# A change to a kernel

A Trainium2 kernel in raw Bass. Each change is traced through the code before it is run; then its result is given, and at the end why.

## The inputs

From the reference program:

~~~python
D_MODEL = 1024
BATCH = 1
SEQ = 256
DEPTH = 1
FOX_HEADS = 8
FOX_HEAD_DIM = 128
FOX_WIDTH = FOX_HEADS * FOX_HEAD_DIM
FOX_BLOCK = 128
GDN_HEADS = 8
GDN_HEAD_K = 128
GDN_HEAD_V = 128
GDN_K_WIDTH = GDN_HEADS * GDN_HEAD_K
GDN_V_WIDTH = GDN_HEADS * GDN_HEAD_V
GDN_CONV = 4
GDN_CONV_CH = 2 * GDN_K_WIDTH + GDN_V_WIDTH
GDN_CHUNK = 64
D_FF = 2816
FFN_CONV = 3
EPS = 1e-6
IN_SIZES = (FOX_WIDTH, FOX_WIDTH, FOX_WIDTH, FOX_HEADS,
            GDN_K_WIDTH, GDN_K_WIDTH, GDN_V_WIDTH, GDN_HEADS, GDN_HEADS, GDN_V_WIDTH,
            D_MODEL, D_MODEL)
D_IN = sum(IN_SIZES)
GRID_W = 64
NA_WIDTH = D_MODEL // 2
NA_HEADS = 8
NA_HEAD_DIM = NA_WIDTH // NA_HEADS
WIN_ROWS_MAX = 8
WIN_COLS = 16
POOL_WIDTH = D_MODEL - NA_WIDTH
POOL_WINDOWS = (2, 4, 8, 16)
POOL_GROUPS = len(POOL_WINDOWS)
POOL_GROUP_DIM = POOL_WIDTH // POOL_GROUPS
MIX_WIDTH = NA_WIDTH + POOL_WIDTH
IN_WIDTH = 3 * NA_WIDTH + POOL_WIDTH
D_FF_2 = -(-8 * D_MODEL // (3 * 256)) * 256
def setup_inputs(seed=0):
    out = dict(first_inputs(seed))
    for name, value in second_inputs(seed + 1).items():
        if name != "x":
            out[name + "_2"] = value
    return out
def setup_inputs(seed=0):
    import zlib
    import numpy as np
    out = dict(_drawn_inputs(seed))
    spreads = {}
    factors = {'gdn_norm': 2.929,
     'norm1_g_2': 4.546,
     'q_norm_g_2': 8.0,
     'k_norm_g_2': 8.0,
     'rpb_2': 19.992,
     'pool_scale_2': 5.232,
     'norm2_g_2': 12.524}
    for name, (base, spread) in spreads.items():
        noise = np.random.default_rng([zlib.crc32(name.encode()), seed]).standard_normal(out[name].shape)
        drawn = base * np.exp(spread * noise) if base else spread * noise
        out[name] = __import__('jax').numpy.asarray(drawn.astype(out[name].dtype))
    for name, factor in factors.items():
        out[name] = (out[name] * factor).astype(out[name].dtype)
    return out
~~~

## The kernel

This version passes the check below. Parts that the changes do not touch are left out, as marked.

~~~python
from contextlib import ExitStack
import numpy as np
import concourse.bass as bass
from concourse import mybir
F32 = mybir.dt.float32
F32R = mybir.dt.float32r
ALU = mybir.AluOpType
ACT = mybir.ActivationFunctionType
AX = mybir.AxisListType
P = 128
T = 256
TT = T // P
D = 1024
KD = D // P
HEADS = 8
# ... lines 16 to 25 left out
GRID = 64
GRID_ROWS = T // GRID
WIN_COLS = 16
# ... lines 29 to 35 left out
SIZES = (D, D, D, HEADS, D, D, D, HEADS, HEADS, D, D, D)
C_FQ, C_FK, C_FV, C_FF, C_GQ, C_GK, C_GV, C_GA, C_GB, C_GZ, C_GF, C_GG = (sum(SIZES[:i]) for i in range(12))
SMALL = 3 * HEADS
# ... lines 39 to 45 left out
N_PARAMS = _at
# ... lines 47 to 52 left out
N_CONSTS = _at
# ... lines 54 to 67 left out
    for kind, j in CONV_ORDER:
# ... lines 69 to 71 left out
        for kind, c0 in (("fq", C_FQ), ("fk", C_FK), ("fv", C_FV)):
            add((kind, j), "mix", kind != "fv", "w_in", 0, KD, c0 + j * PW)
    for kind, x, w, c0 in (("gate_f", "mix", "w_in", C_GF), ("branch_f", "yf", "w_branch_fox", 0),
                           ("gate_g", "mix", "w_in", C_GG), ("branch_g", "yg", "w_branch_gdn", 0)):
# ... lines 76 to 88 left out
    for kind, j, c in (("qk2", 0, 0), ("qk2", 1, 1), ("u2", 0, 6), ("v2", 0, 4)):
# ... lines 90 to 103 left out
PLAN = panels()
# ... lines 105 to 108 left out
END = {PLAN[i][0]: n + 1 for n, (i, _, _) in enumerate(HALVES)}
LAST_HALF = {i: n for n, (i, _, _) in enumerate(HALVES)}
FIRST_HALF = {p[0]: min(n for n, (i, _, _) in enumerate(HALVES) if PLAN[i][0] == p[0]) for p in PLAN}
# ... lines 112 to 141 left out
def build(nc, a, out, scratch_a, scratch_x, scratch_c):
    ctx = ExitStack()
    with ctx:
        def sem(name):
            return ctx.enter_context(nc.semaphore(name))
        BASE, UNIT = 16512, 8192
        def at(name, shape, unit, dt=F32, skip=0):
            return nc.alloc_sbuf_tensor_at(name, shape, dt, offset=BASE + int(unit * UNIT) + skip)[:]
# ... lines 150 to 176 left out
        U0 = at("U0", [P, HEADS, DH], 20)
        U1 = at("U1", [P, HEADS, DH], 20.5)
        nwT = at("nwT", [P, HEADS, P], 11)
        S1 = at("S1", [P, HEADS, DH], 11.5)
        o_tok = at("o_tok", [P, UNITS, DH], 14)
        qfT = at("qfT", [P, HEADS, T], 21)
        kfT = at("kfT", [P, HEADS, T], 22)
        yfh = at("yf_hi", [P, HEADS, T], 21, F32R)
        yfl = at("yf_lo", [P, HEADS, T], 22, F32R)
        vf = at("vf", [P, TT, D], 23)
        gz = at("gz", [P, TT, D], 24)
        gate_f = at("gate_f", [P, KD, T], 0)
        gate_g = at("gate_g", [P, KD, T], 18)
        ygh = at("yg_hi", [P, HEADS, T], 17, F32R)
        ygl = at("yg_lo", [P, HEADS, T], 19, F32R)
        h = at("h", [P, TT, D], 24)
        yh, yl = at("y_hi", [P, KD, T], 12, F32R), at("y_lo", [P, KD, T], 13, F32R)
# ... lines 194 to 200 left out
        qk2 = at("qk2", [P, 2, TT, 2, PW], 17)
        v2, u2 = at("v2", [P, TT, NA_W], 18), at("u2", [P, TT, NA_W], 18.5)
        q2T = at("q2T", [P, 4, T], 19)
        k2T = at("k2T", [P, 4, T], 19.5)
        bias2 = at("bias2", [P, HEADS, TT, T], 20)
        band = at("band", [P, 4, TT, T], 22)
# ... lines 207 to 209 left out
        sq2 = at("sq2", [P, TT, 2, PW], 23.5)
        mixh, mixl = at("mix_hi", [P, KD, T], 11, F32R), at("mix_lo", [P, KD, T], 12, F32R)
        na_p = [at(f"na_p{i}", [P, TT, T], 13, skip=2048 * i) for i in range(4)]
        na_pT = [at(f"na_pT{i}", [P, TT, T], 14, skip=2048 * i) for i in range(4)]
# ... lines 214 to 223 left out
        cst = small("constants", [P, N_CONSTS])
        prm = small("params", [P, N_PARAMS])
        st = small("stats", [P, 160])
# ... lines 227 to 229 left out
        wsm = at("small_raw", [P, KD, SMALL], 15)
        wsmh = at("small_hi", [P, KD, SMALL], 15, F32R, skip=1024)
        wsml = at("small_lo", [P, KD, SMALL], 15, F32R, skip=2048)
        row_nc = at("minus_c_rows", [HEADS, T], 0, skip=1024)
# ... lines 234 to 239 stand in the diff
        def C(name):
            lo, hi = CONSTS[name]
            return cst[:, lo:hi]
        def PR(name):
            lo, hi = PARAMS[name]
# ... lines 245 to 251 stand in the diff
        gsm = gts[:, 0:48].rearrange("p (t c) -> p t c", t=2)
        gateT = gts[0:SMALL, 264:264 + T]
        z = gts[:, 48:80].rearrange("p (t c) -> p t c", t=2)
# ... lines 255 to 260 left out
        beta_u = st[:, 16:32]
        gc_u = st[:, 32:48]
        egc_u = st[:, 48:64]
        kdec_s = st[:, 64:72]
        ss_k, ss_q = st[:, 88:104], st[:, 104:120]
        nst = st[:, 48:48 + 32].rearrange("p (h c) -> p h c", c=4)
        def col2(i):
            return slice(i * PW, (i + 1) * PW)
        def wide(i):
            return slice(i * WIDE, (i + 1) * WIDE)
        def four_units(b):
            return slice(4 * b, 4 * b + 4)
        def fox_stats(hh):
            return st[:, 128 + 4 * hh:130 + 4 * hh], st[:, 130 + 4 * hh:132 + 4 * hh]
# ... lines 275 to 288 left out
        def qk_sums(j):
            return st[:, 16 * (1 + j):16 * (2 + j)]
        def fconv(s, j, c, back):
            w = PARAMS["fconv"][0] + (s * KF + 2 * j + c) * 3 + 2 - back
            return prm[:, w:w + 1]
        def gconv(p, c, back):
# ... lines 295 to 301 stand in the diff
        s_hi, s_lo, s_half = sem("half_hi_split"), sem("half_lo_split"), sem("half_multiplied")
        s_filled = [sem(f"bank_filled{i}") for i in range(8)]
        s_emptied = [sem(f"bank_emptied{i}") for i in range(8)]
        s_minus_half, s_zeros = sem("minus_half_set"), sem("zeros_set")
        s_sq_act, s_sq_dve = sem("row_squares_by_act"), sem("row_squares_by_dve")
# ... lines 307 to 313 stand in the diff
        s_copied = sem("conv_product_copied")
        s_gz_tanh = sem("gz_tanh")
        s_sm_hi, s_sm_lo = sem("small_hi_split"), sem("small_lo_split")
# ... lines 317 to 389 left out
        weights = {"w_in": a["w_in"][0], "w_branch_fox": a["w_branch_fox"][0], "w_branch_gdn": a["w_branch_gdn"][0],
# ... lines 391 to 393 left out
        def w_rows(w, k0, kt, c0, n):
            return w[k0 * P:(k0 + kt) * P, c0:c0 + n].rearrange("(k p) c -> p k c", p=P)
        def panel_view(flat, how, k0, kt):
            n = WIDE if how == "wide" else PW
# ... lines 398 to 401 left out
        X_OF = {"mix": (xhi, xlo), "ffn": (xhi, xlo), "norm1": (xhi, xlo), "norm2": (xhi, xlo), "yf": (yfh, yfl),
                "yg": (ygh, ygl), "y": (yh, yl), "act": (acth, actl), "act2": (acth, actl), "na": (mixh, mixl),
                "pooled": (mixh, mixl)}
        def x_ready(x, kx):
            j = kx // 2
            if x in ("mix", "ffn", "norm1", "norm2"):
# ... lines 408 to 421 left out
        def tensor_program(e):
            def mm(o, l, r, start=True, stop=True):
                return e.matmul(o, l, r, start=start, stop=stop, skip_group_check=True)
            waited = set()
            def gemm(n):
                i, k0, kt = HALVES[n - 1]
                key, x, how, _, kp, _, _, _ = PLAN[i]
                first, last = n - 1 == FIRST_HALF[key], n == END[key]
                targets = [(*key, 0), (*key, 1)] if how == "wide" else [key]
                if first:
# ... lines 432 to 438 left out
                for j in range(2):
                    js = slice(j * P, (j + 1) * P)
                    o = bank_of(targets[j]) if how == "wide" else bank_of(key)[:, j * 256:(j + 1) * 256]
                    begin = first and (how == "wide" or j == 0)
                    for k in range(kt):
# ... lines 444 to 447 left out
                        for m, (xx, ww) in enumerate(((xh, hi), (xl, hi), (xh, lo))):
                            l, r = (ww[:, k, js], xx[:, kx, :]) if how == "fm" else (xx[:, kx, js], ww[:, k, :])
                            i_ = mm(o, l, r, begin and k == 0 and m == 0, last and k == kt - 1 and m == 2)
                    if how == "wide" and last and j == 0:
                        i_.then_inc(will_fill(targets[0]), 1)
                i_.then_inc(s_half, 1)
            def turn_x(x, j):
                key = ("turn", x, j)
                b3 = pairs(side(key))
                for s, v in room(key):
                    e.wait_ge(s, v)
# ... lines 459 to 465 stand in the diff
                bank = side(key)
                for s, v in room(key):
                    e.wait_ge(s, v)
                e.wait_ge(s_rms, order)
                for m in range(TT):
                    i_ = mm(bank[:, m * P:(m + 1) * P], rsq[:, m:m + 1].broadcast_to([P, P]), ident)
                i_.then_inc(will_fill(key), 1)
            def conv_turn(c):
# ... lines 474 to 479 left out
                for f in range(2):
                    for t in range(TT):
                        i_ = e.transpose(b4[:, 2 * f + t, :], tmp[:, f, t * P:(t + 1) * P], ident)
                i_.then_inc(will_fill(key), 1)
            def gates_pe(stage):
# ... lines 485 to 488 left out
                if stage == 0:
                    e.wait_ge(s_sm_lo, 1)
                    for k in range(KD):
                        for m, (xx, ww) in enumerate(((xhi, wsmh), (xlo, wsmh), (xhi, wsml))):
                            i_ = mm(bank[0:SMALL, 0:T], ww[:, k, :], xx[:, k, :], k == 0 and m == 0,
                                    k == KD - 1 and m == 2)
                if stage == 1:
                    e.wait_ge(*emptied(("gates", 0)))
                    for m in range(TT):
                        i_ = e.transpose(bank[:, m * SMALL:(m + 1) * SMALL], gateT[:, m * P:(m + 1) * P],
                                         ident[0:SMALL, 0:SMALL])
                lg0, lg1 = lg[:, 0, :], lg[:, 1, :]
                if stage == 2:
                    e.wait_ge(s_consts, 16)
                    e.wait_ge(s_gv, GV_LG)
                    mm(bank[:, 0:8], upper, lg0[:, 8:16])
                    mm(bank[:, 8:16], upper, lg1[:, 8:16])
                    i_ = mm(bank[:, 16:24], ones, lg0[:, 8:16])
                if stage == 3:
                    for b0, c0 in ((0, 0), (256, 8)):
                        mm(bank[0:8, b0:b0 + 128], lg0[:, c0:c0 + 8], upper)
                        if c0 == 0:
                            mm(bank[0:8, b0 + 128:b0 + 256], lg0[:, 0:8], ones, True, False)
                        i_ = mm(bank[0:8, b0 + 128:b0 + 256], lg1[:, c0:c0 + 8], upper, c0 != 0, True)
                i_.then_inc(will_fill(key), 1)
            def turn_units(name, src, b):
# ... lines 515 to 518 left out
                for u in range(4):
                    i_ = e.transpose(b4[:, u, :], src[:, 4 * b + u, :], ident)
# ... lines 521 to 617 left out
            def fox_scores(hh):
# ... lines 619 to 625 left out
                mm(bank[:, P:3 * P], qfT[:, hh, P:T], kfT[:, hh, :]).then_inc(will_fill(key), 1)
# ... lines 627 to 635 left out
            def fox_values(hh):
# ... lines 637 to 645 left out
                mm(bank[:, P:T], vf[:, 1, vs], pT[:, 2 * P:3 * P], False, True).then_inc(will_fill(key), 1)
            def qk_turn(j, s_):
                key = ("qk_turn", j, s_)
                b3 = pairs(side(key))
# ... lines 650 to 656 left out
            def na_scores(hh):
                key = ("na_s", hh)
                b3 = pairs(side(key))
# ... lines 660 to 664 left out
                for m in range(TT):
                    i_ = mm(b3[:, m, :], q2T[p0:p0 + NA_DIM, hh // 2, m * P:(m + 1) * P],
                            k2T[p0:p0 + NA_DIM, hh // 2, :])
                i_.then_inc(will_fill(key), 1)
            def na_turn(hh):
# ... lines 670 to 674 left out
                for k in range(2):
                    for m in range(TT):
                        i_ = e.transpose(c3[:, k, m * P:(m + 1) * P], na_p[hh % 4][:, m, k * P:(k + 1) * P], ident)
                i_.then_inc(will_fill(key), 1)
            def na_values(hh):
# ... lines 680 to 688 left out
                for m in range(TT):
                    e.wait_ge(*emptied(("v2", 0, m)))
                hs = slice(hh * NA_DIM, (hh + 1) * NA_DIM)
                for k in range(2):
                    i_ = mm(bank[p0:p0 + NA_DIM, 0:T], v2[:, k, hs], na_pT[hh % 4][:, k, :],
# ... lines 694 to 698 left out
            def pool_mean(g):
# ... lines 700 to 703 left out
                for m in range(TT):
# ... lines 705 to 707 left out
                for m, to in enumerate((slice(0, P + POOL_REACH), slice(P - POOL_REACH, T))):
                    i_ = mm(bank[:, to], u2[:, m, gs], band[:, g, m, to], m == 0, m == 1)
                i_.then_inc(will_fill(key), 1)
            def pool_out(g):
# ... lines 712 to 716 left out
                e.wait_ge(s_wpool, 16)
                mm(bank[:, 0:T], wpool[:, g, :], poolT[:, g, :]).then_inc(will_fill(key), 1)
            e.wait_ge(s_ident, 16)
# ... lines 720 to 731 stand in the diff
                    conv_turn(CONV_AT[n - 5])
                if n == 40:
                    e.wait_ge(s_kn, 2)
# ... lines 735 to 790 left out
                for x, kind in (("ffn", "out"), ("norm1", "down"), ("norm2", "out2")):
# ... lines 792 to 815 left out
        def scalar_program(e):
            def copy(o, i_, scale=1.0):
                return e.activation(o, i_, ACT.Copy, scale=scale)
            def split(n):
                if n > STEPS:
                    return
                i, k0, kt = HALVES[n - 1]
                e.wait_ge(s_raw[i % 3], LANDED[i])
                if n > 4:
                    e.wait_ge(s_half, n - 4)
                how = PLAN[i][2]
                copy(panel_view(whi[(n - 1) % 4], how, 0, kt), panel_view(raw[i % 3], how, k0, kt)).then_inc(s_hi, 1)
            def row_squares(sums, src, order):
                if order > 1:
                    e.wait_ge(s_sq_act, order - 1)
                e.activation(norm_junk[0][:, 0:src.shape[-1]], src[:, 0, :], ACT.Square,
                             accum_out=sums).then_inc(s_sq_act, 1)
            def turn_x(x, j, gain):
                b3 = pairs(bank_of(("turn", x, j)))
                e.wait_ge(*filled(("turn", x, j)))
                for k in range(2):
                    f = 2 * j + k
                    i_ = copy(xhi[:, f, :], b3[:, k, :], gain[:, f:f + 1])
                i_.then_inc(s_xhi, 1)
            def row_factor(x):
                e.wait_ge(*filled(("row", x)))
                copy(norm_row, bank_of(("row", x))[:, 0:T]).then_inc(empties(("row", x)), 1)
# ... lines 843 to 846 left out
            def conv_copy(c):
                p = CONVS[c]
                b3 = pairs(bank_of(p))
# ... lines 850 to 881 left out
            def turned(name, dst, b):
                e.wait_ge(*filled((name, b)))
                copy(dst[:, four_units(b), :], units(bank_of((name, b)))).then_inc(empties((name, b)), 1)
            def level_px(lv):
# ... lines 886 to 891 left out
                copy(columns(PX, lv, 1, 0)[lower], src).then_inc(empties(key), 1)
            def four(name, b, dst, scale=1.0):
                e.wait_ge(*filled((name, b)))
                copy(dst, units(bank_of((name, b))), scale).then_inc(empties((name, b)), 1)
# ... lines 896 to 902 left out
            def fox_turned(hh):
# ... lines 904 to 906 left out
                copy(fox_pT[hh % 2], bank_of(("fox_t", hh))[:, 0:3 * P]).then_inc(empties(("fox_t", hh)), 1)
            def fox_hi(hh):
                e.wait_ge(*filled(("fox_y", hh)))
                copy(yfh[:, hh, :], bank_of(("fox_y", hh))[:, 0:T]).then_inc(s_yf_hi, 1)
            def fox_project(kind, j):
                e.wait_ge(*product((kind, j)))
                dst, scale = (qfT, float(DH) ** -0.5) if kind == "fq" else (kfT, 1.0)
                copy(dst[:, 2 * j:2 * j + 2, :], pairs(bank_of((kind, j))), scale).then_inc(empties((kind, j)), 1)
# ... lines 915 to 918 left out
            def mix_hi(j):
                e.wait_ge(s_mixed, j + 1)
                copy(yh[:, 2 * j:2 * j + 2, :], gate_g[:, 2 * j:2 * j + 2, :]).then_inc(s_y_hi, 1)
            def ffn_copy(s, j):
# ... lines 923 to 925 left out
                for c in range(2):
                    i_ = copy(ff_acc[j % 2][s][:, c, :], ff_raw[(2 * j + s) % 3][:, c, :], fconv(s, j, c, 0))
# ... lines 928 to 933 left out
            def ffn_hi(j):
                e.wait_ge(s_f_mul, j + 1)
                copy(acth[:, 2 * j:2 * j + 2, :], ff_tanh[j % 4]).then_inc(s_f_hi, 1)
            def by_token(kind, j):
                dst = {"qk2": qk2[:, j].rearrange("p t s c -> p t (s c)"), "u2": u2, "v2": v2}[kind]
                e.wait_ge(s_rms2, 3)
                for m in range(TT):
                    e.wait_ge(*product_of((kind, j), m))
                    copy(dst[:, m, :], bank_of((kind, j, m)), rsq[:, 2 + m:3 + m]).then_inc(empties((kind, j, m)), 1)
            def qk_squares(j):
                if j:
                    e.wait_ge(s_n_ss, j)
                for m in range(TT):
                    e.wait_ge(*emptied(("qk2", j, m)))
                e.activation(sq2, qk2[:, j], ACT.Square).then_inc(s_n_sq, 1)
            def qk_turned(j, s_):
                e.wait_ge(s_h2, 2)
                e.wait_ge(*filled(("qk_turn", j, s_)))
                dst, gain = (k2T, "kg") if s_ else (q2T, "qg")
                copy(dst[:, 2 * j:2 * j + 2, :], pairs(bank_of(("qk_turn", j, s_))), PR(gain)) \
                    .then_inc(empties(("qk_turn", j, s_)), 1)
            def na_exp(hh):
                nm, sums = nst[:, hh, 0:2], nst[:, hh, 2:4]
                e.wait_ge(*emptied(("na_s", hh)))
                for m in range(TT):
# ... lines 959 to 961 left out
            def na_turned(hh):
# ... lines 963 to 965 left out
                copy(na_pT[hh % 4], pairs(bank_of(("na_t", hh)))).then_inc(empties(("na_t", hh)), 1)
            def na_hi(hh):
                e.wait_ge(*filled(("na_v", hh)))
                copy(mixh[:, hh // 2, :], bank_of(("na_y", hh // 2))[:, 0:T]).then_inc(s_na_hi, 1)
            def pool_hi(g):
                e.wait_ge(*filled(("pool_y", g)))
                copy(mixh[:, 4 + g, :], bank_of(("pool_y", g))[:, 0:T], PR("pool_scale")[:, g:g + 1]) \
# ... lines 973 to 976 left out
                e.wait_ge(*emptied(("up2", 0, j)))
                e.activation(f2_tanh[j % 4], ff_acc[j % 2][0], ACT.Tanh, scale=0.5).then_inc(s_g_tanh, 1)
# ... lines 979 to 995 stand in the diff
                    e.wait_ge(s_small_f, 16)
                    e.wait_ge(s_small_ab, 16)
                    copy(wsmh, wsm).then_inc(s_sm_hi, 1)
# ... lines 999 to 1033 left out
                if n == 67:
                    for b in range(2):
                        e.wait_ge(*filled(("x_turn2", b)))
                        copy(X[0:64, 8 * b:8 * b + 8, 0:64], bank_of(("x_turn2", b))[0:64].rearrange(
# ... lines 1038 to 1054 left out
                if n == 80:
                    e.wait_ge(s_o_rs, 1)
                    for b in range(4):
                        e.wait_ge(*filled(("yg", b)))
                        copy(ygh[:, 2 * b:2 * b + 2, :].rearrange("p h (t q) -> p (h t) q", t=2),
# ... lines 1060 to 1077 left out
                    if n == min(END["branch_g", j] + 1, END["branch_g", 3]):
                        mix_hi(j)
                if n == 64:
                    e.wait_ge(s_inv_zero, 2)
                    level_px(1)
                    fox_hi(7)
                for x, kind, gain, first in (("ffn", "out", "norm_ffn", 4), ("norm1", "down", "norm1", 6),
                                             ("norm2", "out2", "norm2", 10)):
                    for c in range(2):
                        if n == END[kind, c] + 1:
                            if x == "norm1":
                                e.wait_ge(s_gained, c + 1)
                                row_squares(row_sums[:, 1, 0, c:c + 1], norm_gain[c], first + 2 * c + 2)
                            for j in (2 * c, 2 * c + 1):
                                turn_x(x, j, PR(gain))
                        if n == END[kind, c]:
                            e.wait_ge(*emptied((kind, c, 0)))
                            row_squares(row_sums[:, 0, 0, c:c + 1], h[:, :, wide(c)],
                                        first + (2 * c if x == "norm1" else c) + 1)
                if n == END["out", 1] + 3:
                    row_factor("ffn")
                if n == END["out2", 1] + 3:
                    row_factor("norm2")
# ... lines 1101 to 1104 left out
                if n in TAIL_AT:
                    ffn_tanh(TAIL_AT[n])
                if n == END["up", 1, KF // 2 - 1]:
                    ffn_hi(KF // 2 - 2)
                if n == END["qk2", 0]:
                    e.wait_ge(s_rms, 3)
                    e.wait_ge(s_sq_dve, 10)
                    e.wait_ge(*filled(("turn", "norm1", 3)))
                    for m in range(TT):
                        copy(h[:, m, :], h[:, m, :], rsq[:, m:m + 1]).then_inc(s_h2_row, 1)
                if n - 4 in QK_AT:
                    for s_ in range(2):
                        qk_turned(QK_AT[n - 4], s_)
# ... lines 1118 to 1121 left out
                for v in NA_AT.get(n, ()):
# ... lines 1123 to 1125 left out
                    if 0 <= v - 3 < HEADS:
                        na_turned(v - 3)
                    if 0 <= v - 1 < HEADS:
# ... lines 1129 to 1138 left out
        def vector_program(e):
            def split(n):
                if n > STEPS:
                    return
                i, k0, kt = HALVES[n - 1]
                w = (n - 1) % 4
                e.wait_ge(s_hi, n)
                hi, lo = (panel_view(x[w], PLAN[i][2], 0, kt) for x in (whi, wlo))
                e.tensor_tensor(lo, panel_view(raw[i % 3], PLAN[i][2], k0, kt), hi.bitcast(F32),
                                ALU.subtract).then_inc(s_lo, 1)
            def row_squares(sums, src, order):
                if order > 1:
                    e.wait_ge(s_sq_dve, order - 1)
                e.tensor_tensor_reduce(norm_junk[1][:, 0:src.shape[-1]], src[:, 1, :], src[:, 1, :], 1.0, 0.0, ALU.mult,
                                       ALU.add, sums).then_inc(s_sq_dve, 1)
            def row_means(dst, sums, order, squares_done):
                e.wait_ge(s_sq_act, squares_done)
                e.wait_ge(s_sq_dve, squares_done)
                e.tensor_reduce(dst, sums, AX.X, ALU.add).then_inc(s_msum, 1)
                e.wait_ge(s_msum, order)
                e.tensor_scalar(rsq[:, 0:2], rsq[:, 0:2], 1.0 / D, EPS, ALU.mult, ALU.add).then_inc(s_mean, 1)
            def turn_x(x, j, gain, order):
                b3 = pairs(bank_of(("turn", x, j)))
                e.wait_ge(s_xhi, order)
                for k in range(2):
                    f = 2 * j + k
                    i_ = e.scalar_tensor_tensor(xlo[:, f, :], b3[:, k, :], gain[:, f:f + 1], xhi[:, f, :].bitcast(F32),
                                                ALU.mult, ALU.subtract)
                i_.then_inc(empties(("turn", x, j)), 1)
# ... lines 1168 to 1287 left out
            def fox_bias(hh):
                nm, _ = fox_stats(hh)
# ... lines 1290 to 1298 left out
            def fox_normalise(hh):
                _, sums = fox_stats(hh)
# ... lines 1301 to 1351 left out
            def mask_rpb(hh):
                rows = bias2[:, hh].rearrange("p t (r c) -> p (t r) c", c=GRID)
                e.tensor_tensor(rows, rows, C("window").unsqueeze(1).broadcast_to([P, TT * GRID_ROWS, GRID]), ALU.add) \
# ... lines 1355 to 1366 left out
            def na_bias(hh):
                pb, nm = na_p[hh % 4], nst[:, hh, 0:2]
                b3 = pairs(bank_of(("na_s", hh)))
# ... lines 1370 to 1373 left out
                for m in range(TT):
                    i_ = e.tensor_tensor_reduce(pb[:, m, :], b3[:, m, :], bias2[:, hh, m, :], -1.0, -3 * NEG, ALU.add,
                                                ALU.min, nm[:, m:m + 1])
                i_.then_inc(empties(("na_s", hh)), 1)
            def na_normalise(hh):
# ... lines 1379 to 1382 left out
                for m in range(TT):
# ... lines 1384 to 1410 left out
            def ffn2_lo(j):
                e.wait_ge(s_g_hi, j + 1)
# ... lines 1413 to 1422 stand in the diff
            e.tensor_scalar(PR("gdn_norm"), PR("gdn_norm"), 0.5, None, ALU.mult)
# ... lines 1424 to 1437 stand in the diff
                    e.wait_ge(s_sm_hi, 1)
                    e.tensor_tensor(wsml, wsm, wsmh.bitcast(F32), ALU.subtract).then_inc(s_sm_lo, 1)
                if n == 15:
                    e.wait_ge(*filled(("gates", 0)))
                    e.tensor_copy(gateT, bank_of(("gates", 0))[0:SMALL, 0:T]).then_inc(empties(("gates", 0)), 1)
# ... lines 1443 to 1486 left out
                if n == 40:
                    for c, (kind, _) in enumerate(CONVS):
# ... lines 1489 to 1533 left out
                if n == 74:
                    for m, s in enumerate(UNIT_HALVES):
                        e.wait_ge(s_osq, m + 1)
                        e.tensor_reduce(st[:, s], X[:, s, :], AX.X, ALU.add).then_inc(s_oss, 1)
                if n == 75:
                    e.wait_ge(s_oss, 2)
                    e.tensor_scalar(st[:, 0:16], st[:, 0:16], 1.0 / DH, EPS, ALU.mult, ALU.add).then_inc(s_o_ms, 1)
                if n == 77:
                    e.wait_ge(s_o_rs, 1)
                    e.wait_ge(s_ogz, 2)
                    for s in UNIT_HALVES:
                        e.tensor_tensor(o_tok[:, s, :], o_tok[:, s, :], per_unit(st[:, s], 8), ALU.mult) \
# ... lines 1546 to 1559 left out
                for j in range(4):
                    if n == END["fv", j]:
                        e.wait_ge(*product(("fv", j)))
                        e.tensor_copy(vf[:, :, col2(j)], pairs(bank_of(("fv", j)))).then_inc(empties(("fv", j)), 1)
# ... lines 1564 to 1573 left out
                    fox_lo(7)
                if n == 72:
                    four("s1", 0, S1[:, 0:4, :])
                    four("u1", 0, U1[:, 0:4, :])
                    four("o0", 0, tile_of(o_tok, 0)[:, 0:4, :])
                    four("o1", 0, tile_of(o_tok, 1)[:, 0:4, :])
                for x, kind, gain, first in (("ffn", "out", "norm_ffn", 4), ("norm1", "down", "norm1", 6),
                                             ("norm2", "out2", "norm2", 10)):
                    turn0 = {"ffn": 4, "norm1": 8, "norm2": 12}[x]
                    if n == END[kind, 0] and x == "ffn":
                        e.wait_ge(s_h_in, 16)
                    if n == END[kind, 0] and x == "norm2":
                        e.wait_ge(s_h2, 2)
                    for c in range(2):
                        if n == END[kind, c] + 1:
                            if x == "norm1":
                                e.wait_ge(s_gained, c + 1)
                                row_squares(row_sums[:, 1, 1, c:c + 1], norm_gain[c], first + 2 * c + 2)
                            for j in (2 * c, 2 * c + 1):
                                turn_x(x, j, PR(gain), turn0 + j + 1)
                        if n == END[kind, c]:
                            add_to_h(kind, c)
                            e.wait_ge(*emptied((kind, c, 1)))
                            row_squares(row_sums[:, 0, 1, c:c + 1], h[:, :, wide(c)],
                                        first + (2 * c if x == "norm1" else c) + 1)
                    if n == END[kind, 1] + 1:
                        S = 2 if x == "norm1" else 1
                        row_means(rsq[:, 0:2 * S].rearrange("p (s m) -> p s m", s=S), row_sums[:, 0:S],
                                  *{"ffn": (2, 6), "norm1": (3, 10), "norm2": (4, 12)}[x])
                        if x == "norm1":
                            r, r2 = rsq[:, 0:2], rsq[:, 2:4]
                            e.wait_ge(s_rms, 3)
                            e.tensor_tensor(r2, r2, r, ALU.mult).then_inc(s_rms2, 1)
                            e.wait_ge(s_rms2, 1)
                            e.tensor_tensor(r2, r2, r, ALU.mult).then_inc(s_rms2, 1)
# ... lines 1609 to 1618 left out
                for s, j in UP_AT.get(n, ()):
                    if j == 0 and s == 0:
                        e.wait_ge(*emptied(("row", "ffn")))
# ... lines 1622 to 1632 left out
                for v in NA_AT.get(n, ()):
# ... lines 1634 to 1636 left out
                    if 0 <= v - 2 < HEADS:
                        na_normalise(v - 2)
                    if 0 <= v < HEADS:
# ... lines 1640 to 1648 left out
                for s, j in UP2_AT.get(n, ()):
                    if j == 0 and s == 0:
                        e.wait_ge(*emptied(("row", "norm2")))
# ... lines 1652 to 1655 left out
        def pool_program(e):
# ... lines 1657 to 1672 left out
            def gained(c):
                for m in range(TT):
                    e.wait_ge(*emptied(("down", c, m)))
# ... lines 1676 to 1691 left out
            power(rsq[:, 0:2], 2).then_inc(s_rms, 1)
            for n in range(1, STEPS + 1):
                if n == 27:
                    e.wait_ge(s_consts, 16)
# ... lines 1696 to 1743 left out
                if n == 75:
                    e.wait_ge(s_o_ms, 1)
                    power(st[:, 0:16], 16).then_inc(s_o_rs, 1)
# ... lines 1747 to 1749 left out
                    for m in range(TT):
                        e.tensor_tensor(tile_of(o_tok, m), tile_of(o_tok, m),
                                        gz[:, m].rearrange("p (h d) -> p h d", h=HEADS), ALU.mult).then_inc(s_ogz, 1)
                if n - 1 in FOX_AT and FOX_AT[n - 1] + 1 < HEADS:
# ... lines 1754 to 1768 left out
                if n == END["out", 1] + 1:
                    e.wait_ge(s_mean, 2)
                    power(rsq[:, 0:2], 2).then_inc(s_rms, 1)
                if n - 1 in TAIL_AT:
                    ffn_mul(TAIL_AT[n - 1])
                for c in range(2):
                    if n == END["down", c]:
# ... lines 1776 to 1778 left out
                if n == END["down", 1] + 1:
                    e.wait_ge(s_mean, 3)
                    power(rsq[:, 0:2], 2).then_inc(s_rms, 1)
                    e.wait_ge(s_mean, 4)
                    power(rsq[:, 2:4], 2).then_inc(s_rms, 1)
                if n == END["qk2", 0]:
                    for m in range(TT):
# ... lines 1786 to 1790 left out
                if n == END["out2", 1] + 1:
                    e.wait_ge(s_mean, 5)
                    power(rsq[:, 0:2], 2).then_inc(s_rms, 1)
                if n - 1 in TAIL2_AT:
                    ffn2_mul(TAIL2_AT[n - 1])
        def sync_program(e):
            def fetch(i):
                if i >= len(PLAN):
                    return
                _, _, how, w, k0, kt, c0, apart = PLAN[i]
                if i >= 3:
                    e.wait_ge(s_lo, LAST_HALF[i - 3] + 1)
                dst = panel_view(raw[i % 3], how, 0, kt)
                parts = 2 if apart != PW else 1
                n = dst.shape[-1] // parts
                for s in range(parts):
                    e.dma_start(dst[:, :, s * n:(s + 1) * n], w_rows(weights[w], k0, kt, c0 + s * apart, n)) \
                        .then_inc(s_raw[i % 3], 16)
            def load_key_bias(hh):
# ... lines 1810 to 1827 stand in the diff
            for n in range(1, STEPS + 1):
# ... lines 1829 to 1834 stand in the diff
                    e.wait_ge(*emptied(("gates", 3)))
                    e.dma_start(scratch_c[1], row_gc).then_inc(s_gc_rows_out, 16)
                    e.wait_ge(s_rows_out, 16)
                    load_key_bias(0)
                    e.wait_ge(s_gc_rows_out, 16)
                    e.dma_start(decayT.rearrange("p u t -> p (u t)"), rows_of(1, 0, HEADS * T)).then_inc(s_gc_in, 16)
# ... lines 1841 to 1862 left out
                if n - 1 in FOX_AT and FOX_AT[n - 1] + 1 < HEADS:
                    e.wait_ge(*emptied(("fox_s", FOX_AT[n - 1])))
                    load_key_bias(FOX_AT[n - 1] + 1)
                if n == END["branch_g", 3]:
                    e.wait_ge(s_ogz, 2)
                    e.dma_start(h, x_rows).then_inc(s_h_in, 16)
# ... lines 1869 to 1882 left out
            for c in range(2):
                for m in range(TT):
                    e.wait_ge(*emptied(("down2", c, m)))
                    e.dma_start(out_rows[:, m, wide(c)], h[:, m, wide(c)]).then_inc(s_out, 16)
# ... lines 1887 to 1894 left out
def _constants():
# ... lines 1896 to 1904 left out
    first = np.clip(q_col - WIN_COLS // 2, 0, GRID - WIN_COLS)
# ... lines 1906 to 1920 left out
def kernel(**inputs):
# ... lines 1922 to 1927 left out
    params = np.empty((P, N_PARAMS), np.float32)
    for name, v in (("norm_mix", tiles(g("norm_mix")[0])), ("norm_ffn", tiles(g("norm_ffn")[0])),
                    ("norm1", tiles(g("norm1_g_2")[0])), ("norm2", tiles(g("norm2_g_2")[0])),
# ... lines 1931 to 1955 left out
~~~

## The check

Each version is built for the chip and then run in the instruction-level simulator with its race detector on. The run must end, and the outputs must be finite and agree with the reference within bounds. A version can fail by a data race, a semaphore race, a deadlock, NaN or inf, wrong values, a read of memory that it has not written, or a refusal by the build. The simulator fills memory that was never written with NaN and refuses most reads of bytes that still belong to an earlier tile.

## Change 1, to the kernel above

~~~diff
--- before.py
+++ after.py
@@ -234,6 +234,7 @@
         row_gc = at("gc_rows", [HEADS, T], 0)
         gts = at("gates", [P, 528], 0, skip=2048)
         norm_junk = [at(f"norm_junk{m}", [P, WIDE], 10, skip=2048 * m) for m in range(2)]
+        diag_rsq = at("diag_rsq", [P, TT, P], 11)
         norm_gain = [at(f"norm_gained{i}", [P, TT, WIDE], 0, skip=4096 * i) for i in range(2)]
         squares = [at(f"squares{i}", [P, 2, T], 14, skip=2048 * i) for i in range(3)]
         zeros = at("zeros", [P, 512], 20)
@@ -245,7 +246,7 @@
             return prm[:, lo:hi]
         ident, upper, ones = C("ident"), C("upper"), C("ones")[:, 0:1].broadcast_to([P, P])
         minus_half = st[:, 127:128]
-        x_sums = st[:, 0:8].rearrange("p (m j) -> p m j", m=2)
+        x_sums = st[:, 0:4].rearrange("p (m c) -> p m c", m=2)
         row_sums = st[:, 0:8].rearrange("p (s m c) -> p s m c", s=2, m=2)
         rsq = st[:, 120:124]
         row2 = norm_row.unsqueeze(1).broadcast_to([P, 2, T])
@@ -295,7 +296,7 @@
             w = PARAMS["gconv"][0] + (8 * KINDS[p[0]] + 2 * p[1] + c) * 4 + 3 - back
             return prm[:, w:w + 1]
         TOK = {"k": tok_k, "q": tok_q, "v": tok_v}
-        s_x = [sem(f"x_landed{j}") for j in range(4)]
+        s_x = [[sem(f"x_landed{m}_{c}") for c in range(2)] for m in range(TT)]
         s_ident, s_consts, s_params = sem("identity_landed"), sem("constants_landed"), sem("params_landed")
         s_small_f, s_small_ab = sem("small_f_landed"), sem("small_ab_landed")
         s_raw = [sem(f"panel_landed{i}") for i in range(3)]
@@ -307,7 +308,7 @@
         s_gained = sem("gained_h")
         s_msum, s_mean, s_rms, s_rms2 = sem("square_sums"), sem("square_means"), sem("row_rms"), sem("row_rms_products")
         s_prm = sem("params_scaled")
-        s_h_act, s_h_dve = sem("h_scaled_by_act"), sem("h_scaled_by_dve")
+        s_diag = [sem(f"diag_rsq{m}") for m in range(TT)]
         s_xhi = sem("x_hi_turned")
         s_taps, s_tanh, s_gated = sem("conv_taps"), sem("conv_tanh"), sem("conv_gated")
         s_ksq_act, s_ksq_dve = sem("unit_squares_by_act"), sem("unit_squares_by_dve")
@@ -459,7 +460,8 @@
                 for k in range(2):
                     for m in range(TT):
                         f = 2 * j + k
-                        i_ = e.transpose(b3[:, k, m * P:(m + 1) * P], h[:, m, f * P:(f + 1) * P], ident)
+                        o, tile = b3[:, k, m * P:(m + 1) * P], h[:, m, f * P:(f + 1) * P]
+                        i_ = mm(o, tile, diag_rsq[:, m]) if x == "mix" else e.transpose(o, tile, ident)
                 i_.then_inc(will_fill(key), 1)
             def row_factor(x, order):
                 key = ("row", x)
@@ -720,12 +722,17 @@
             e.wait_ge(s_zeros, 1)
             for _ in range(WARM_UP):
                 mm(banks[0], zeros[:, 0:P], zeros)
-            for j in range(4):
-                e.wait_ge(s_h_act, min(j + 1, 2))
-                e.wait_ge(s_h_dve, (1, 2, 4, 6)[j])
+            for m in range(TT):
+                for c in range(2):
+                    e.wait_ge(s_x[m][c], 16)
+                e.wait_ge(s_diag[m], 1)
+            for j in range(2):
                 turn_x("mix", j)
             for n in range(1, STEPS + 1):
                 gemm(n)
+                if n == 1:
+                    for j in range(2, 4):
+                        turn_x("mix", j)
                 if n in (15, 17, 25, 27):
                     gates_pe((15, 17, 25, 27).index(n))
                 if n - 5 in CONV_AT:
@@ -979,17 +986,22 @@
             def ffn2_hi(j):
                 e.wait_ge(s_g_mul, j + 1)
                 copy(acth[:, 2 * j:2 * j + 2, :], f2_tanh[j % 4]).then_inc(s_g_hi, 1)
-            for j in range(4):
-                e.wait_ge(s_x[j], 16)
-                row_squares(x_sums[:, 0, j:j + 1], h[:, :, col2(j)], j + 1)
+            x_rows = a["x"][0].rearrange("(t p) d -> p t d", p=P)
+            for c in range(2):
+                e.dma_start(h[:, 1, wide(c)], x_rows[:, 1, wide(c)]).then_inc(s_x[1][c], 16)
+            e.dma_start(prm, a["params"]).then_inc(s_params, 16)
+            for c in range(2):
+                e.wait_ge(s_x[0][c], 16)
+                row_squares(x_sums[:, 0, c:c + 1], h[:, :, wide(c)], c + 1)
             e.wait_ge(s_rms, 1)
-            for j in range(2):
-                copy(h[:, 0, col2(j)], h[:, 0, col2(j)], rsq[:, 0:1]).then_inc(s_h_act, 1)
+            e.wait_ge(s_ident, 16)
+            copy(diag_rsq[:, 0], ident, rsq[:, 0:1]).then_inc(s_diag[0], 1)
+            split(1)
             e.wait_ge(s_prm, 1)
             for j in range(4):
                 turn_x("mix", j, PR("norm_mix"))
-                if j != 2:
-                    split((1, 2, 0, 3)[j])
+                if j in (1, 2):
+                    split(j + 1)
             for n in range(1, STEPS + 1):
                 split(n + 3)
                 if n == 13:
@@ -1413,10 +1425,10 @@
                 e.tensor_tensor(actl[:, 2 * j:2 * j + 2, :], f2_tanh[j % 4], acth[:, 2 * j:2 * j + 2, :].bitcast(F32),
                                 ALU.subtract).then_inc(s_g_lo, 1)
             e.memset(zeros, 0.0).then_inc(s_zeros, 1)
-            for j in range(4):
-                e.wait_ge(s_x[j], 16)
-                row_squares(x_sums[:, 1, j:j + 1], h[:, :, col2(j)], j + 1)
-            row_means(rsq[:, 0:2], x_sums, 1, 4)
+            for c in range(2):
+                e.wait_ge(s_x[1][c], 16)
+                row_squares(x_sums[:, 1, c:c + 1], h[:, :, wide(c)], c + 1)
+            row_means(rsq[:, 0:2], x_sums, 1, 2)
             e.wait_ge(s_params, 16)
             e.tensor_scalar(PR("gconv"), PR("gconv"), 0.5, None, ALU.mult)
             e.tensor_scalar(PR("fconv")[:, 0:KF * 3], PR("fconv")[:, 0:KF * 3], 0.5, None, ALU.mult)
@@ -1424,14 +1436,13 @@
             e.tensor_tensor(PR("norm1"), PR("norm1"), PR("norm_final"), ALU.mult)
             e.tensor_scalar(PR("qg"), PR("qg"), float(NA_DIM) ** -0.5, None, ALU.mult).then_inc(s_prm, 1)
             e.wait_ge(s_rms, 1)
-            for j in range(4):
-                for m in range(0 if j >= 2 else 1, TT):
-                    e.tensor_scalar(h[:, m, col2(j)], h[:, m, col2(j)], rsq[:, m:m + 1], None, ALU.mult) \
-                        .then_inc(s_h_dve, 1)
+            e.wait_ge(s_ident, 16)
+            e.tensor_scalar(diag_rsq[:, 1], ident, rsq[:, 1:2], None, ALU.mult).then_inc(s_diag[1], 1)
+            split(1)
             for j in range(4):
                 turn_x("mix", j, PR("norm_mix"), j + 1)
-                if j != 2:
-                    split((1, 2, 0, 3)[j])
+                if j in (1, 2):
+                    split(j + 1)
             for n in range(1, STEPS + 1):
                 split(n + 3)
                 if n == 13:
@@ -1810,18 +1821,11 @@
                 e.dma_start(key_bias[:, 0:P], rows_of(0, hh, P)).then_inc(s_kb_in, 16)
                 e.dma_start(key_bias[:, P:3 * P], rows_of(0, hh, T)).then_inc(s_kb_in, 16)
             x_rows = a["x"][0].rearrange("(t p) d -> p t d", p=P)
-            e.dma_start(h[:, :, col2(0)], x_rows[:, :, col2(0)]).then_inc(s_x[0], 16)
+            for c in range(2):
+                e.dma_start(h[:, 0, wide(c)], x_rows[:, 0, wide(c)]).then_inc(s_x[0][c], 16)
             e.dma_start(cst[:, 0:P], a["constants"][:, 0:P]).then_inc(s_ident, 16)
-            for j in range(1, 4):
-                e.dma_start(h[:, :, col2(j)], x_rows[:, :, col2(j)]).then_inc(s_x[j], 16)
-            e.dma_start(prm, a["params"]).then_inc(s_params, 16)
-            fetch(0)
-            e.dma_start(cst[:, P:], a["constants"][:, P:]).then_inc(s_consts, 16)
-            fetch(1)
-            e.dma_start(wsm[:, :, 0:HEADS], w_rows(weights["w_in"], 0, KD, C_FF, HEADS)).then_inc(s_small_f, 16)
-            e.dma_start(wsm[:, :, HEADS:SMALL], w_rows(weights["w_in"], 0, KD, C_GA, 2 * HEADS)) \
-                .then_inc(s_small_ab, 16)
-            fetch(2)
+            for i in range(3):
+                fetch(i)
             for i in range(3):
                 if LAST_HALF[i] + 1 <= 3:
                     fetch(i + 3)
@@ -1829,6 +1833,12 @@
                 for i in range(len(PLAN)):
                     if LAST_HALF[i] + 1 == n + 3:
                         fetch(i + 3)
+                if n == 3:
+                    e.dma_start(wsm[:, :, 0:HEADS], w_rows(weights["w_in"], 0, KD, C_FF, HEADS)).then_inc(s_small_f, 16)
+                    e.dma_start(wsm[:, :, HEADS:SMALL], w_rows(weights["w_in"], 0, KD, C_GA, 2 * HEADS)) \
+                        .then_inc(s_small_ab, 16)
+                if n == 6:
+                    e.dma_start(cst[:, P:], a["constants"][:, P:]).then_inc(s_consts, 16)
                 if n == 27:
                     e.wait_ge(s_gv, GV_ROW)
                     e.dma_start(scratch_c[0], row_nc).then_inc(s_rows_out, 16)
~~~

### Trace

1. The diff, hunk by hunk.
- `diag_rsq` is new: [P, 2, 128] fp32, 1024 bytes at unit 11.
- `x_sums` shrinks from `st[:, 0:8]` to `st[:, 0:4]`, viewed as [P, 2, 2].
- `s_x` becomes 2 by 2 semaphores.
- `s_h_act` and `s_h_dve` go, and `s_diag[0..1]` come.
- `turn_x` on PE: for "mix" it is a matmul of h against `diag_rsq`.
- PE start: waits on `s_x` and `s_diag`; turns 0 and 1 come before the loop, turns 2 and 3 after `gemm(1)`.
- ACT start: three DMAs, two `row_squares` (orders 1, 2), diag 0, `split(1)`, turns mixed with splits 2 and 3.
- DVE start: two `row_squares`, `row_means(..., 1, 2)`, diag 1, `split(1)`, the same mix.
- Sync: x tile 0 in two DMAs, identity, three fetches; the small weights move to n == 3 and the other constants to n == 6.

2. Landing of x. Sync loads `h[:, 0, wide(c)]` into `s_x[0][c]`, and ACT loads `h[:, 1, wide(c)]` into `s_x[1][c]`. Each semaphore has one DMA of 16, so full arrival is unambiguous. ACT `row_squares` reads `src[:, 0, :]`, tile 0, behind `s_x[0][c]`. DVE reads `src[:, 1, :]` behind `s_x[1][c]`. PE waits for all four. `prm` lands on `s_params`, which DVE waits on before scaling it. The Trainium skill allows DMAs from the ACT queue.

3. Sums. ACT writes `x_sums[:, 0, c]` (columns 0, 1) and DVE writes `x_sums[:, 1, c]` (columns 2, 3). `row_means` waits for both counters at 2 and reduces the last axis into `rsq[:, 0:2]`: one value per tile. `norm_junk` is 2048 bytes each, 512 fp32, and `src.shape[-1]` is 512, so it fits. The second junk write waits for count 1.

4. Is the diagonal right? `copy(diag_rsq[:, 0], ident, rsq[:, 0:1])` scales partition p, a token, by rsq. ACT and DVE both wait on `s_rms` 1, raised by `power(rsq[:, 0:2], 2)`, and on `s_ident`. The matmul computes lhsT.T @ rhs with lhsT = h tile [token, feature], giving [feature, token] times rsq[token]. That equals the old scaled transpose. Both operands are fp32 in SBUF, and PE waits on `s_diag[m]` 1 each.

5. What the removed waits protected. `s_h_act`/`s_h_dve` ordered in-place scaling of h against the transposes. No in-place scaling remains, so PE reads DMA-written bytes behind `s_x`. Bytes at unit 11 are later used by `nwT`, `S1` and `mixh`; what precedes them there is in left-out lines.

6. Can `gemm(1)` block on turns 2 and 3, which PE issues after it? `x_ready` uses `j = kx // 2`. The body of `HALVES` is left out, but the split scheme with `k0, kt` suggests that `gemm(1)` takes one half of four k tiles, so it needs j = 0 and 1 only. ACT runs split 1, turns 0, 1, split 2, turn 2, split 3, turn 3. It waits at turn 2 for PE, which reaches that after `gemm(1)`, needing `s_lo` 1 and turns 0, 1 from DVE. DVE has the same order. No cycle shows there. Splits stay in order 1, 2, 3, then `split(n + 3)` gives 4, so `s_hi >= n` and `s_lo` stay aligned.

7. Moved loads. ACT waits for `s_small_f` and `s_small_ab` near n == 13; Sync issues them in its trip 3. Gates stage 2 on PE and pool at n == 27 wait on `s_consts` 16, and Sync issues that load at n == 6. Sync's earlier fetches wait on `s_lo`, which advances with the early splits. The destination `cst[:, P:]` is disjoint from the identity columns.

8. Shared counters. `row_squares` also serves the later norms: `if order > 1: e.wait_ge(s_sq_act, order - 1)`. The x phase formerly made four increments on each of `s_sq_act` and `s_sq_dve`; it now makes two. Who else uses the numbers? `("ffn", "out", "norm_ffn", 4)` calls `row_squares(..., first + c + 1)`, orders 5 and 6. The diff changes none of these.
- Old count: 4 for x, 2 for ffn (6, matching `"ffn": (2, 6)`), 4 for norm1 (10), 2 for norm2 (12). The thresholds 6, 10 and 12 close exactly, so the printed calls account for every increment.
- New count before ffn: 2.

9. Run ACT at n == END["out", 0]. It passes `e.wait_ge(*emptied(("out", 0, 0)))`, then `row_squares` with order 5 waits `s_sq_act >= 4`. The value is 2. Only `row_squares` raises that semaphore, and the next call on ACT is the one that is waiting. Could a left-out line add two? The closing totals 6, 10, 12 leave no room for one, and no hunk adds any.

10. DVE at the same n: `add_to_h`, then order 5 waits `s_sq_dve >= 4` with the value 2. It stops too. Even past that, `row_means` for ffn wants 6 where only 4 would exist. Pool then waits on `s_mean` 2 for ever, and PE runs out of turned "ffn" tiles.

11. Is anything met earlier? The new early accesses (h, `diag_rsq`, `x_sums`) each have a wait. The neighbouring ACT and DVE instructions on `rsq` are separated by `s_mean` and `s_rms`. The bank assignment for turns 2 and 3 after `gemm(1)` rests on left-out lines; `room(key)` is waited on before each turn.

12. Weighing. The missing two increments on both counters are certain on every schedule: the waits for 4 can never be met. Possible earlier trouble in unit 11 bytes or in bank order is unsupported by the printed lines. The forecast is a hang at the ffn norm's row squares.

Verdict before the run: it deadlocks (chance of passing: 3 in 100).

### Result

The version deadlocked.

~~~text
DeadlockException: Deadlock detected!
simulate(): machine quiescent with 44 timeline(s) still parked — deadlock:
  core 0 I-10067: parked on SemWait { wait: SyncWait { sync_type: semaphore, id: 137, ant_name: Some("square_means"), wait_mode: sem_ge_imm, wait_value: Some(2), wait_reg: None }, receive_overhead_ns: 35 }
  core 0 I-10334: parked on SemWait { wait: SyncWait { sync_type: semaphore, id: 113, ant_name: Some("half_lo_split"), wait_mode: sem_ge_imm, wait_value: Some(96), wait_reg: None }, receive_overhead_ns: 0 }
  core 0 I-3235: parked on SemWait { wait: SyncWait { sync_type: semaphore, id: 113, ant_name: Some("half_lo_split"), wait_mode: sem_ge_imm, wait_value: Some(96), wait_reg: None }, receive_overhead_ns: 29 }
[cut]
~~~

## Trying a fix

Steps 8 to 10 found this fault. The first printed line is Pool's `s_mean` 2 (`square_means`), starved by the order-5 waits. The two `half_lo_split` 96 waits follow; the list is cut. All shared-counter thresholds, including ACT's `s_sq_dve` 10 at `qk2`, must drop by two.

~~~diff
--- before.py
+++ after.py
@@ -1094,6 +1094,6 @@
                     level_px(1)
                     fox_hi(7)
-                for x, kind, gain, first in (("ffn", "out", "norm_ffn", 4), ("norm1", "down", "norm1", 6),
-                                             ("norm2", "out2", "norm2", 10)):
+                for x, kind, gain, first in (("ffn", "out", "norm_ffn", 2), ("norm1", "down", "norm1", 4),
+                                             ("norm2", "out2", "norm2", 8)):
                     for c in range(2):
                         if n == END[kind, c] + 1:
@@ -1121,5 +1121,5 @@
                 if n == END["qk2", 0]:
                     e.wait_ge(s_rms, 3)
-                    e.wait_ge(s_sq_dve, 10)
+                    e.wait_ge(s_sq_dve, 8)
                     e.wait_ge(*filled(("turn", "norm1", 3)))
                     for m in range(TT):
@@ -1589,6 +1589,6 @@
                     four("o0", 0, tile_of(o_tok, 0)[:, 0:4, :])
                     four("o1", 0, tile_of(o_tok, 1)[:, 0:4, :])
-                for x, kind, gain, first in (("ffn", "out", "norm_ffn", 4), ("norm1", "down", "norm1", 6),
-                                             ("norm2", "out2", "norm2", 10)):
+                for x, kind, gain, first in (("ffn", "out", "norm_ffn", 2), ("norm1", "down", "norm1", 4),
+                                             ("norm2", "out2", "norm2", 8)):
                     turn0 = {"ffn": 4, "norm1": 8, "norm2": 12}[x]
                     if n == END[kind, 0] and x == "ffn":
@@ -1611,5 +1611,5 @@
                         S = 2 if x == "norm1" else 1
                         row_means(rsq[:, 0:2 * S].rearrange("p (s m) -> p s m", s=S), row_sums[:, 0:S],
-                                  *{"ffn": (2, 6), "norm1": (3, 10), "norm2": (4, 12)}[x])
+                                  *{"ffn": (2, 4), "norm1": (3, 8), "norm2": (4, 10)}[x])
                         if x == "norm1":
                             r, r2 = rsq[:, 0:2], rsq[:, 2:4]
~~~

Both counters now run 2 after x, 4 after ffn, 8 after norm1 and 10 after norm2, and each order waits for the preceding one. The `qk2` wait matches the norm1 total, so it neither hangs nor passes early. The `s_msum` orders and `turn0` count other events and stay. The remaining risks are a threshold in a left-out line and a later fault that the deadlock hid; the printed totals make a pass likely. Chance of passing: 86 in 100.

The patched version passed the check.

The run confirms the renumbering together: the patched version passed in the simulator and was not run on a chip. It cures the fault: each wait again equals the increments made before it, and no wait is dropped. It gives up no part of the change and no overlap. No run tested one hunk alone, so the need for the `qk2` wait of 8 rests on the count. The printed part of the message shows no wait on `s_sq_act` or `s_sq_dve`, only waits that follow from them; that ACT and DVE stopped there rests on the count and on the pass after the renumbering. "All shared-counter thresholds" is too wide: `row_means(rsq[:, 0:2], x_sums, 1, 2)` already had its new value.

## Why change 1 failed

The rule comes from the code: `row_squares` waits for `order - 1` on its own engine's counter and adds one, so an order above the number of calls before it plus one is never met, and a lower one no longer waits for the call just before it. Before the change, four opening calls on each engine made the bases 4, 6 and 10 correct.

A chip would hang too (not run): no instruction can supply the missing increments, and the Trainium skill's page on debugging hangs lists unsatisfiable semaphore waits as a cause.

The trace in hindsight. The forecast was right. Step 8 decided it by setting the old totals against the new start, and steps 9 and 10 followed both engines to their waits. Step 8 did not list the ACT wait `e.wait_ge(s_sq_dve, 10)` at `END["qk2", 0]`, which carries the same stale count. Step 10 ended with PE out of turned "ffn" tiles, which the message does not bear out: of the two waits for `half_lo_split` 96, one fits Sync's `fetch`, and the other is most likely PE's in the left-out lines of `gemm`, since a stopped DVE makes no further `s_lo` increments. That does not touch the cause. Step 6 rested on the left-out body of `HALVES`. Step 5 left open what uses unit 11 before `nwT`, `S1` and `mixh`, and step 11 left the bank order of the late turns to left-out lines. The patched version keeps all of these unchanged and met no fault there in the simulator, so those doubts are settled for the check only. No second fault showed.

To carry over. When a change alters how many times a shared counter is raised in an early phase, recompute every later hard-coded value on that counter: order bases, reduction thresholds and waits on another engine.
